# A change to a kernel

A Trainium2 kernel in raw Bass for eight cores. Each change is traced through the code before it is run; then its result is given, and at the end why.

## The inputs

From the reference program:

~~~python
D_MODEL = 1024
BATCH = 16
SEQ = 2048
DEPTH = 2
EPS = 1e-6
POOL_WINDOWS = (2, 4, 8, 16)
POOL_GROUPS = 4
POOL_DH = D_MODEL // 8
POOL_WIDTH = POOL_GROUPS * POOL_DH
CONV_WIDTH = D_MODEL // 2
CONV_K = 3
AB_IN = POOL_WIDTH + 3 * CONV_WIDTH
AB_OUT = POOL_WIDTH + CONV_WIDTH
SGU_CHUNK = 128
SGU_GROUPS = 4
SGU_DH = D_MODEL // 8
SGU_WIDTH = SGU_GROUPS * SGU_DH
SB_HEADS = 8
SB_DH = 64
SB_WIDTH = SB_HEADS * SB_DH
SB_BLOCK = 128
CD_IN = 2 * SGU_WIDTH + 3 * SB_WIDTH
CD_OUT = SGU_WIDTH + SB_WIDTH
D_FF = 4 * D_MODEL
N_AB = (DEPTH + 1) // 2
N_CD = DEPTH // 2
kernel_name = 'hybrid_pool_conv_sgu_stickbreak_trunk'
def setup_inputs(seed: int = 0) -> dict:
    key = jax.random.key(seed)
    ks = jax.random.split(key, 20)
    nrm = jax.random.normal
    f32 = jnp.float32
    res_scale = 1.0 / math.sqrt(2 * DEPTH)
    return {
        'x': nrm(ks[0], (BATCH, SEQ, D_MODEL), f32),
        'mix_norm_g': 1.0 + 0.01 * nrm(ks[1], (DEPTH, D_MODEL), f32),
        'mlp_norm_g': 1.0 + 0.01 * nrm(ks[2], (DEPTH, D_MODEL), f32),
        'ab_w_in': nrm(ks[3], (N_AB, D_MODEL, AB_IN), f32) * D_MODEL ** -0.5,
        'pool_w': nrm(ks[4], (N_AB, POOL_GROUPS, POOL_DH, POOL_DH), f32) * POOL_DH ** -0.5,
        'pool_scale': 1.0 + 0.02 * nrm(ks[5], (N_AB, POOL_GROUPS, POOL_DH), f32),
        'conv_w': nrm(ks[6], (N_AB, CONV_K, CONV_WIDTH), f32) * CONV_K ** -0.5,
        'conv_b': 0.01 * nrm(ks[7], (N_AB, CONV_WIDTH), f32),
        'ab_w_out': nrm(ks[8], (N_AB, AB_OUT, D_MODEL), f32) * AB_OUT ** -0.5 * res_scale,
        'cd_w_in': nrm(ks[9], (N_CD, D_MODEL, CD_IN), f32) * D_MODEL ** -0.5,
        'sgu_norm_g': 1.0 + 0.01 * nrm(ks[10], (N_CD, SGU_WIDTH), f32),
        'sgu_norm_b': 0.01 * nrm(ks[11], (N_CD, SGU_WIDTH), f32),
        'sgu_w': nrm(ks[12], (N_CD, SGU_GROUPS, SGU_CHUNK, SGU_CHUNK), f32) * SGU_CHUNK ** -0.5,
        'sgu_b': 1.0 + 0.01 * nrm(ks[13], (N_CD, SGU_GROUPS, SGU_CHUNK), f32),
        'cd_w_out': nrm(ks[14], (N_CD, CD_OUT, D_MODEL), f32) * CD_OUT ** -0.5 * res_scale,
        'mlp_w1': nrm(ks[15], (DEPTH, D_MODEL, D_FF), f32) * D_MODEL ** -0.5,
        'mlp_w2': nrm(ks[16], (DEPTH, D_FF, D_MODEL), f32) * D_FF ** -0.5 * res_scale,
        'final_norm_g': 1.0 + 0.01 * nrm(ks[17], (D_MODEL,), f32),
    }
~~~

## The kernel

This version passes the check below. Parts that the changes do not touch are left out, as marked.

~~~python
import contextlib
import numpy as np
import concourse.bass as bass
import concourse.mybir as mybir
from concourse.bass_utils import run_bass_kernel_spmd
F32 = mybir.dt.float32
BF16 = mybir.dt.bfloat16
AF = mybir.ActivationFunctionType
ALU = mybir.AluOpType
NCORES = 8
SEQ = 2048
D = 1024
NSEQ = 2
EPS = 1e-6
NEG = -30000.0
ENGS = ("pe", "act", "dve", "pool", "sp")
# ... lines 17 to 51 left out
    def __init__(self):
        self.w = None
        self.rs = []
class Op:
    __slots__ = ("eng", "fn", "deps", "dma", "dur", "lat", "nbytes", "idx", "late", "start", "end",
                 "sig", "chan", "val", "val2", "vc", "waits", "succ", "npend", "ready", "aset", "boost")
SEMLAT = 0.12
# ... lines 59 to 66 stand in the diff
    def alias(self, new, old):
        pend = []
        for t in old:
            if t.w is not None:
                pend.append(t.w)
            pend.extend(t.rs)
        pend = list(dict.fromkeys(pend))
        for t in new:
            t.rs = t.rs + pend
    def op(self, eng, fn, rd=(), wr=(), dur=0.1, dma=None, nbytes=0, lat=0.0, aset=None, boost=0.0):
        o = Op()
        o.boost = boost
        o.eng = eng
        o.fn = fn
        o.dma = dma
        o.dur = dur
        o.lat = lat
        o.nbytes = nbytes
        o.aset = aset
        o.idx = len(self.ops)
        o.sig = dma is not None
        deps = {}
        for t in rd:
            if t.w is not None:
                deps[t.w] = 1
        for t in wr:
            if t.w is not None:
                deps[t.w] = 1
            for r in t.rs:
                deps[r] = 1
        o.deps = list(deps)
        for t in rd:
            t.rs.append(o)
        for t in wr:
            t.w = o
            t.rs = []
        self.ops.append(o)
        return o
    def order(self):
# ... lines 106 to 120 left out
        for o in reversed(ops):
            extra = o.dur if o.eng == "pe" else o.dur * STRETCH + SLACK
            if o.dma is not None:
                extra += DMA_FIX + 2.0 * o.nbytes / 1e6 / DMA_RATE
            extra += o.lat
# ... lines 126 to 141 left out
        while len(out) < n:
            best = None
            for e in ENGS:
# ... lines 145 to 148 left out
                else:
                    continue
                if best is None or s < best[0]:
# ... lines 152 to 160 left out
            if o.aset is not None and o.aset != aset:
                if aset is not None:
                    d += 1.4
                aset = o.aset
            free[e] = s + d
            end = s + d
            if o.dma is not None:
                dma_free = max(dma_free, s + d + 0.5) + o.nbytes / 1e6 / DMA_RATE
                end = dma_free + DMA_FIX
            end += o.lat
            o.end = end
# ... lines 172 to 177 stand in the diff
                    x.ready = r
                x.npend -= 1
                if x.npend == 0:
                    heap_push(ready[x.eng], (x.ready, x.idx))
        self.seq = out
        return out
    def place_waits(self):
# ... lines 185 to 187 left out
        by = {e: [] for e in ENGS}
        for o in self.seq:
            if o.dma is not None:
                g = gen.get(o.dma, 0) + 1
                gen[o.dma] = g
                o.chan = ("dma", o.dma)
# ... lines 194 to 201 left out
            for d in sorted(o.deps, key=lambda d: -d.end):
                if o.eng == "pe" and d.eng == "pe" and d.dma is None:
                    continue
                if c.get(d.chan, -1) >= d.val:
                    continue
# ... lines 207 to 212 left out
            o.waits = list(best.values())
# ... lines 214 to 216 left out
        self.by = by
        self.dma_keys = list(gen)
        for e in ENGS:
            k = 0
            for o in by[e]:
                if o.dma is None and o.sig:
                    k += 1
                    o.val2 = k
    def prepare(self, nc, st, finals):
        esem = {e: st.enter_context(nc.semaphore("s_" + e)) for e in ENGS}
        dsem = {k: st.enter_context(nc.semaphore("d_%d" % i)) for i, k in enumerate(self.dma_keys)}
        def semval(d):
            if d.dma is not None:
                return dsem[d.dma], 16 * d.val
            return esem[d.eng], d.val2
        def run(name, eng):
            for o in self.by[name]:
# ... lines 234 to 237 left out
                if o.dma is not None:
                    ins.then_inc(dsem[o.dma], 16)
                elif o.sig:
                    ins.then_inc(esem[name], 1)
        def wait_for(eng, d):
            s, v = semval(d)
            eng.wait_ge(s, v)
# ... lines 245 to 251 left out
class GOp:
    __slots__ = ("eng", "fn", "waits", "dma", "chan", "val", "sig", "vc", "idx", "val2")
class GSched:
# ... lines 255 to 259 left out
    def alias(self, new_lts, old_lts):
        pend = []
        for t in old_lts:
            if t.w is not None:
                pend.append(t.w)
            pend.extend(t.rs)
        for t in new_lts:
            t.rs = list(t.rs) + pend
    def op(self, eng, fn, reads=(), writes=(), dma_key=None):
        o = GOp()
        o.eng = eng
        o.fn = fn
        o.dma = dma_key is not None
        o.sig = o.dma
        o.idx = len(self.ops[eng])
        deps = []
        for t in reads:
            if t.w is not None:
                deps.append(t.w)
        for t in writes:
            if t.w is not None:
# ... lines 281 to 283 left out
        waits = []
        for d in deps:
            if (not d.dma) and (not o.dma) and d.eng == "pe" and eng == "pe":
                continue
            if cur.get(d.chan, -1) >= d.val:
                continue
# ... lines 290 to 298 left out
        o.waits = list(best.values())
        if o.dma:
            g = self.dma_gen.get(dma_key, 0) + 1
            self.dma_gen[dma_key] = g
            o.chan = ("dma", dma_key)
# ... lines 304 to 357 left out
def _prep_weights(inp):
# ... lines 359 to 401 left out
    cf = np.concatenate([
        gv, rc.reshape(128, 64),
        np.tile(inp["sgu_norm_g"][0].reshape(1, 512), (128, 1)),
        np.tile(inp["sgu_norm_b"][0].reshape(1, 512), (128, 1)),
        np.tile(inp["sgu_b"][0].reshape(1, 512), (128, 1)),
        np.full((128, 512), -0.5, np.float32),
# ... lines 408 to 419 left out
    sg = np.concatenate([wT, tril], axis=1).astype(np.float32)
    return dict(wblk=wblk, wmov=wmov, cf=cf, cb=cb, sg=sg)
def _prep_new(inp):
    def col(v, n):
        return v.reshape(n, 128).T
    cf = np.zeros((128, 144), np.float32)
# ... lines 426 to 437 left out
    bsb = np.ascontiguousarray(np.broadcast_to(inp["sgu_b"][0].reshape(1, 512), (128, 512))).astype(np.float32)
# ... lines 439 to 445 left out
class GeneralBuilder:
# ... lines 447 to 449 left out
        self.S = GSched(nc)
        self.xT, self.wblk, self.wmov, self.cf_d, self.cb_d, self.sg_d, self.oT = dram
# ... lines 452 to 457 left out
        self.blk_use = 0
        self.bank_rr = 0
    def sb(self, name, shape, dt, off=None):
# ... lines 461 to 463 left out
        nbytes = n * (4 if dt == F32 else 2)
        nbytes = (nbytes + 31) // 32 * 32
# ... lines 466 to 475 left out
        self.xn, _ = self.sb("xn", [128, 8, SEQ], BF16)
        self.mix, _ = self.sb("mix", [128, 8, SEQ], BF16)
        self.wring, _ = self.sb("wring", [128, GRING, 1024], BF16)
        self.cf, _ = self.sb("cfs", [128, 2176], F32)
        self.cb, _ = self.sb("cbs", [128, 1152], BF16)
        self.wmt, _ = self.sb("wmt", [128, 512], BF16)
        self.ms, _ = self.sb("ms", [128, 2, 512], F32)
# ... lines 483 to 519 left out
        self.sgst, o = self.sb("sgst", [128, 1024], F32, off=o)
# ... lines 521 to 577 left out
        self.S.alias([t for t in cur if t not in keep], old)
# ... lines 579 to 623 left out
        S = self.S
# ... lines 625 to 631 left out
    def load_x(self, s):
        for t in range(4):
            for c in range(8):
                ts = slice(t * 512, (t + 1) * 512)
                self.S.op("sp", (lambda c, ts: (lambda e: e.dma_start(
                    out=self.hT[:, c, ts], in_=self.xT[s, c * 128:(c + 1) * 128, ts])))(c, ts),
                          writes=[self.L_h[c][t]], dma_key=("h", c, t))
    def rmsnorm(self, gcol, final_seq=None):
        S = self.S
        hT, ms, cf = self.hT, self.ms, self.cf
# ... lines 642 to 647 left out
        for t in range(4):
# ... lines 649 to 655 left out
            S.op("act", (lambda bi, m: (lambda e: e.activation(out=ms[:, m, :], in_=self.bank_ap(bi), func=AF.Ln,
                                                               scale=1.0 / D, bias=cf[:, 60:61])))(bi, m),
                 reads=[self.L_bank[bi], self.L_cf], writes=[self.L_ms[m]])
            S.op("act", (lambda m: (lambda e: e.activation(out=ms[:, m, :], in_=ms[:, m, :], func=AF.Exp,
                                                           scale=-0.5)))(m),
# ... lines 661 to 687 left out
        S = self.S
# ... lines 689 to 709 left out
    def layer0(self):
        S = self.S
        cf = self.cf
# ... lines 713 to 735 left out
        for i in range(4):
# ... lines 737 to 772 left out
            while d < wdw:
                dst = (PX1, PX2)[k % 2]
# ... lines 775 to 797 left out
    def layer1(self):
        S = self.S
        cf = self.cf
# ... lines 801 to 812 left out
        bsb = cf[:, 1152:1664]
# ... lines 814 to 938 left out
    def att_item(self, a, ln, h, Tq, b, zi, avb):
        S = self.S
# ... lines 941 to 981 left out
        def st2():
            rd = L_q + L_k + [self.L_cb, L_Lp] + ([] if first else [L_Cs])
            S.op("pe", lambda pe: zmm(pe, True), reads=rd, writes=L_z)
# ... lines 985 to 1004 left out
    def build(self, st):
        self.blk_total = self.nseq * NBLK
        self.setup()
        for s in range(self.nseq):
            assert self.blk_use == s * NBLK
            self.load_x(s)
# ... lines 1011 to 1013 left out
        return self.S.prepare(st, final_waits=self.out_ops)
class Builder:
    def __init__(self, wseq=None):
        nc = self.nc = bass.Bass("TRN2", target_bir_lowering=False)
        self.S = Sched()
# ... lines 1019 to 1021 left out
        self.cf_d = nc.dram_tensor("cf", [128, 2176], F32, kind="ExternalInput").ap()
        self.cb_d = nc.dram_tensor("cb", [128, 1152], F32, kind="ExternalInput").ap()
        self.sg_d = nc.dram_tensor("sg", [128, 1024], F32, kind="ExternalInput").ap()
        self.ncf_d = nc.dram_tensor("ncf", [128, 144], F32, kind="ExternalInput").ap()
        self.bsb_d = nc.dram_tensor("bsb", [128, 512], F32, kind="ExternalInput").ap()
        self.ncb_d = nc.dram_tensor("ncb", [128, 1408], F32, kind="ExternalInput").ap()
        self.oT = nc.dram_tensor("oT", [NSEQ, D, SEQ], F32, kind="ExternalOutput").ap()
# ... lines 1029 to 1031 left out
        self.recording = wseq is None
        self.wseq = [] if wseq is None else wseq
        self.blk_next = 0
        self.blk_use = 0
        self.blk_free = 0
        self.rr = {}
        self.finals = []
        self.alloc()
    def sb(self, name, shape, dt, at=None):
# ... lines 1041 to 1043 left out
        nbytes = (n * (2 if dt == BF16 else 4) + 31) // 32 * 32
        if at is None:
            at = self.off
            self.off += nbytes
            assert self.off <= self.lim, (name, self.off)
        return self.nc.alloc_sbuf_tensor_at(name, list(shape), dt, offset=at), at, at + nbytes
    def alloc(self):
        nc = self.nc
        new = self.sb
        self.h = [new("h%d" % s, [128, 2, 8, 512], F32)[0] for s in range(2)]
        xn = [new("xn%d" % s, [128, 2, 8, 512], BF16) for s in range(2)]
        self.xn = [x[0] for x in xn]
        hid = [new("hid%d" % i, [128, 2, 8, 512], BF16) for i in range(2)]
        self.hid = [x[0] for x in hid]
        mx = [new("mix%d" % i, [128, 2, 8, 512], BF16) for i in range(2)]
        self.mx = [x[0] for x in mx]
        self.ring = new("ring", [128, RING, 1024], BF16)[0]
        self.Kh = [new("Kh%d" % s, [128, 4, 256], BF16)[0] for s in range(2)]
        self.Vh = [new("Vh%d" % s, [128, 2, 512], BF16)[0] for s in range(2)]
        self.cf = new("cfs", [128, 144], F32)[0]
        self.R = new("R", [128, 4, 128], F32)[0]
        self.cb = new("cbs", [128, 1408], BF16)[0]
# ... lines 1066 to 1072 stand in the diff
        self.prh = [new("prh%d" % s, [128, 4, 2], F32)[0] for s in range(2)]
        self.pah = [new("pah%d" % s, [128, 4, 16], F32)[0] for s in range(2)]
        self.AT = [new("AT%d" % i, [128, 6, 128], BF16)[0] for i in range(NAT)]
        self.st6 = new("st6", [128, 8, 8], F32)[0]
        at = mx[1][1]
        self.K, _, at = new("K", [128, 4, 1024], BF16, at=at)
        self.V, _, at = new("V", [128, 8, 512], BF16, at=at)
        at = hid[0][1]
        self.XB, _, at = new("XB", [128, 1024], F32, at=at)
        self.PR, _, at = new("PR", [128, 1026], F32, at=at)
        self.Y, _, at = new("Y", [128, 1024], F32, at=at)
        self.PA, _, at = new("PA", [128, 1040], F32, at=at)
        self.X1, _, at = new("X1", [128, 1040], F32, at=at)
        self.X2, _, at = new("X2", [128, 1040], F32, at=at)
# ... lines 1087 to 1093 stand in the diff
        self.stg = [[], []]
        for s in range(2):
            at = xn[s][1]
            for j in range(2):
                self.keep[s][j], _, at = new("keep%d%d" % (s, j), [128, 768], F32, at=at)
                self.C[s][j], _, at = new("C%d%d" % (s, j), [128, 768], F32, at=at)
                self.A[s][j], _, at = new("A%d%d" % (s, j), [128, 768], BF16, at=at)
            assert at <= xn[s][2]
            for j in range(8):
                self.stg[s].append(new("stg%d%d" % (s, j), [128, 512], F32, at=xn[s][1] + j * 2048)[0])
        self.t_h = [[[T() for c in range(8)] for t in range(2)] for s in range(2)]
        self.t_xn = [[[T() for c in range(8)] for t in range(2)] for s in range(2)]
        self.t_hid = [[[T() for c in range(8)] for t in range(2)] for i in range(2)]
        self.t_mx = [[[T() for c in range(8)] for t in range(2)] for i in range(2)]
# ... lines 1108 to 1110 left out
        self.t_cf, self.t_R, self.t_cb, self.t_wmt, self.t_fl, self.t_sg, self.t_ones = T(), T(), T(), T(), T(), T(), T()
        self.t_ms = [T(), T()]
# ... lines 1113 to 1127 left out
    def mx_all(self, i):
        return [x for t in self.t_mx[i] for x in t]
# ... lines 1130 to 1133 left out
    def kv_all(self):
        return [x for a in self.t_K for x in a] + self.t_V
    def att_all(self):
        return self.t_keep + self.t_C + self.t_A
    def bank(self, kind):
        l = BANKS[kind]
        i = self.rr.get(kind, 0)
        self.rr[kind] = i + 1
        return l[i % len(l)]
# ... lines 1143 to 1149 stand in the diff
            src = self.wblk[b] if kind == 0 else self.wmov[b][:, j * 1024:(j + 1) * 1024]
            self.S.op("pool", (lambda slot, src: (lambda e: e.dma_start(out=self.ring[:, slot, :], in_=src)))(slot, src),
                      rd=gate, wr=[self.t_ring[slot]], dur=0.55, dma=("ring", slot), nbytes=230000)
            self.blk_next += 1
    def take(self, key):
        if self.recording:
            self.wseq.append(key)
        self.prefetch()
        assert self.wseq[self.blk_use] == key
        slot = self.blk_use % RING
        self.blk_use += 1
        return slot
    def release(self):
        self.blk_free = self.blk_use
        self.prefetch()
    def mms(self, out, pairs, rd, wr, dur, skip=False):
# ... lines 1166 to 1172 left out
        return self.S.op("pe", fn, rd=rd, wr=wr, dur=dur)
    def acc(self, out, l, r, start, stop, rd, wr, dur=0.22):
        return self.S.op("pe", lambda e: e.matmul(out, lhsT=l, rhs=r, start=start, stop=stop), rd=rd, wr=wr, dur=dur)
    def act(self, out, in_, func, rd, wr, n, aset=None, **kw):
        return self.S.op("act", lambda e: e.activation(out=out, in_=in_, func=func, **kw), rd=rd, wr=wr,
                         dur=0.17 + n * 0.00083, aset=aset)
    def tt(self, eng, out, a, b, op, rd, wr, dur):
        return self.S.op(eng, lambda e: e.tensor_tensor(out=out, in0=a, in1=b, op=op), rd=rd, wr=wr, dur=dur)
    def stt(self, out, a, sc, b, op0, op1, rd, wr, dur=0.8, eng="dve"):
        return self.S.op(eng, lambda e: e.scalar_tensor_tensor(out=out, in0=a, scalar=sc, in1=b, op0=op0, op1=op1),
                         rd=rd, wr=wr, dur=dur)
    def ts(self, eng, out, a, s1, s2, op0, op1, rd, wr, dur):
        kw = {} if op1 is None else {"op1": op1}
        return self.S.op(eng, lambda e: e.tensor_scalar(out=out, in0=a, scalar1=s1, scalar2=s2, op0=op0, **kw),
                         rd=rd, wr=wr, dur=dur)
    def cp(self, eng, out, a, rd, wr, dur):
        return self.S.op(eng, lambda e: e.tensor_copy(out=out, in_=a), rd=rd, wr=wr, dur=dur)
    def proj(self, key, src, t_src, evac, tiles=(0, 1), fine=False):
        slot = self.take(key)
        tr = self.t_ring[slot]
        for t in tiles:
            bi = self.bank("g")
            if fine:
# ... lines 1196 to 1199 left out
                continue
            pairs = [(self.ring[:, slot, k * 128:(k + 1) * 128], src[:, t, k, :]) for k in range(8)]
            self.mms(self.bap(bi), pairs, [tr] + list(t_src[t]), [self.t_bank[bi]], MM8)
            evac(t, bi)
        self.release()
    def setup(self):
        S = self.S
# ... lines 1207 to 1237 stand in the diff
        steps = []
        def squares(q):
            def f():
                r = range(q * 4, q * 4 + 4)
                self.act(xn[:, t, q * 4:q * 4 + 4, :], h[:, t, q * 4:q * 4 + 4, :], AF.Square,
                         [th[c] for c in r], [tx[c] for c in r], 2048)
            return f
        st = {}
        def sums():
            self.tt("dve", xn[:, t, 0:4, :], xn[:, t, 0:4, :], xn[:, t, 4:8, :], ALU.add, tx, tx[0:4], 1.22)
            self.tt("dve", xn[:, t, 0:2, :], xn[:, t, 0:2, :], xn[:, t, 2:4, :], ALU.add, tx[0:4], tx[0:2], 0.69)
            self.tt("dve", xn[:, t, 0, :], xn[:, t, 0, :], xn[:, t, 1, :], ALU.add, tx[0:2], tx[0:1], 0.43)
        def rstd():
            bi = self.bank("n")
            if fine:
                for c in range(8):
                    self.acc(self.bap(bi), self.ones[:], xn[:, t, c, :], c == 0, c == 7, [tx[c], self.t_ones], [self.t_bank[bi]])
            else:
                self.mms(self.bap(bi), [(self.ones[:], xn[:, t, 0, :])], [tx[0], self.t_ones], [self.t_bank[bi]], 0.3)
            m = self.rr.get("ms", 0) % 2
            self.rr["ms"] = m + 1
            st["m"] = m
            self.act(self.ms[m][:], self.bap(bi), AF.Ln, [self.t_bank[bi], self.t_cf], [self.t_ms[m]], 512, aset="ln",
                     scale=1.0 / D, bias=self.cf[:, 60:61])
            self.act(self.ms[m][:], self.ms[m][:], AF.Exp, [self.t_ms[m]], [self.t_ms[m]], 512, aset="ln", scale=-0.5)
        def apply(c0, c1):
            def f():
                m = st["m"]
                for c in range(c0, c1):
                    g = self.cf[:, gcol + c:gcol + c + 1]
                    if final is None:
                        self.stt(xn[:, t, c, :], h[:, t, c, :], g, self.ms[m][:], ALU.mult, ALU.mult,
                                 [th[c], self.t_ms[m], self.t_cf], [tx[c]])
# ... lines 1271 to 1276 stand in the diff
                        self.finals.append(S.op("sp", (lambda dst, j: (lambda e: e.dma_start(out=dst, in_=self.stg[s][j][:])))(dst, j),
# ... lines 1278 to 1284 stand in the diff
    def norm(self, s, gcol, final=None):
        return self.norm_tile(s, 0, gcol, final) + self.norm_tile(s, 1, gcol, final)
    def layer0_in(self, s, p, m, tiles=(0, 1), first=True, last=True):
        S = self.S
        mx, tm = self.mx[m], self.t_mx[m]
        xn, tx = self.xn[s], self.t_xn[s]
        cf = self.cf
        XB, PR, Y, PA, X1, X2, pb = self.XB, self.PR, self.Y, self.PA, self.X1, self.X2, self.pb
        t0 = tiles[0]
        W = 512 * len(tiles)
        fw = W / 1024.0
        fresh = p == 0 and t0 == 0
        more = p == 0 or tiles[-1] == 0
        def begin():
# ... lines 1299 to 1305 stand in the diff
                    bi = self.bank("pool")
                    c = (t - t0) * 512
                    self.mms(self.bap(bi), [(self.cb[:, 128 + g * 128:256 + g * 128], pb[:, c:c + 512])],
                             [self.t_cb, self.t_pb], [self.t_bank[bi]], 0.25)
                    self.act(mx[:, t, g, :], self.bap(bi), AF.Copy, [self.t_bank[bi], self.t_cf], [tm[t][g]], 512,
                             scale=cf[:, 40 + g:41 + g])
            return f
        def xb_step(i):
            def f():
                if i == 0:
                    begin()
                def ev(t, bi):
                    c = (t - t0) * 512
                    self.act(XB[:, c:c + 512], self.bap(bi), AF.Copy, [self.t_bank[bi]], [self.t_XB[t - t0]], 512)
                self.proj((0, 4 * i, 0), xn, tx, ev, tiles, fine=fresh and i == 0)
            return f
        def gc_step(i):
            def f():
                if fresh:
                    S.op("pool", lambda e: e.memset(PR[:, 0:2], 0.0), wr=[self.t_PR], dur=0.1)
                else:
                    self.cp("pool", PR[:, 0:2], self.prh[s][:, i, :], [self.t_prh[s][i]], [self.t_PR], 0.3)
                def ev(t, bi):
                    c = (t - t0) * 512
                    self.tt("dve", PR[:, 2 + c:514 + c], self.bap(bi), XB[:, c:c + 512], ALU.mult,
                            [self.t_bank[bi], self.t_XB[t - t0]], [self.t_PR], 0.69)
                self.proj((0, 4 * i + 1, 0), xn, tx, ev, tiles)
                w0, w1, w2 = (cf[:, 44 + k * 4 + i:45 + k * 4 + i] for k in range(3))
                b = cf[:, 56 + i:57 + i]
                self.act(Y[:, 0:W], PR[:, 2:2 + W], AF.Identity, [self.t_PR, self.t_cf], [self.t_Y], W, scale=w2, bias=b)
                self.stt(Y[:, 0:W], PR[:, 1:1 + W], w1, Y[:, 0:W], ALU.mult, ALU.add, [self.t_PR, self.t_Y, self.t_cf],
                         [self.t_Y], 0.15 + 1.15 * fw)
                self.stt(Y[:, 0:W], PR[:, 0:W], w0, Y[:, 0:W], ALU.mult, ALU.add, [self.t_PR, self.t_Y, self.t_cf],
                         [self.t_Y], 0.15 + 1.15 * fw)
                if more:
                    self.cp("pool", self.prh[s][:, i, :], PR[:, W:W + 2], [self.t_PR], [self.t_prh[s][i]], 0.35)
            return f
        def gb_step(i):
            def f():
                def ev(t, bi):
                    c = (t - t0) * 512
                    self.tt("dve", mx[:, t, 4 + i, :], self.bap(bi), Y[:, c:c + 512], ALU.mult,
                            [self.t_bank[bi], self.t_Y], [tm[t][4 + i]], 0.69)
                self.proj((0, 4 * i + 2, 0), xn, tx, ev, tiles)
                if i > 0:
                    pool_mm(4 - i)()
            return f
        def a_step(i):
            def f():
                g = 3 - i
                wdw = 2 ** (g + 1)
                if fresh:
                    S.op("pool", lambda e: e.memset(PA[:, 0:16], 0.0), wr=[self.t_PA[2]], dur=0.1)
                else:
                    self.cp("pool", PA[:, 0:16], self.pah[s][:, g, :], [self.t_pah[s][g]], [self.t_PA[2]], 0.37)
                def ev(t, bi):
                    c = (t - t0) * 512
                    self.act(PA[:, 16 + c:528 + c], self.bap(bi), AF.Copy, [self.t_bank[bi]], [self.t_PA[t - t0]], 512)
                self.proj((0, 4 * i + 3, 0), xn, tx, ev, tiles)
                tPA = self.t_PA[0:len(tiles)] + [self.t_PA[2]]
                src, tsrc = PA, tPA
                d = 1
                k = 0
                while d < wdw:
                    dst, td = ((X1, self.t_X1), (X2, self.t_X2))[k % 2]
                    k += 1
                    lo = 2 * d
                    self.tt("pool", dst[:, lo:16 + W], src[:, lo:16 + W], src[:, lo - d:16 + W - d], ALU.add, list(tsrc),
                            [td], 0.15 + 1.9 * fw)
                    src, tsrc = dst, [td]
                    d *= 2
                tmp, tt_ = ((X2, self.t_X2), (X1, self.t_X1))[(k - 1) % 2]
                self.stt(pb[:, 0:W], src[:, 16:16 + W], 1.0 / wdw, PA[:, 16:16 + W], ALU.mult, ALU.subtract,
                         list(tsrc) + tPA, [self.t_pb], 0.15 + 1.07 * fw)
                if fresh:
                    self.tt("dve", tmp[:, 16:32], src[:, 16:32], cf[:, 80 + g * 16:96 + g * 16], ALU.mult,
                            list(tsrc) + [self.t_cf], [tt_], 0.16)
                    self.tt("dve", pb[:, 0:16], tmp[:, 16:32], PA[:, 16:32], ALU.subtract, [tt_] + tPA,
                            [self.t_pb], 0.16)
                if more:
                    self.cp("pool", self.pah[s][:, g, :], PA[:, W:W + 16], tPA, [self.t_pah[s][g]], 0.35)
# ... lines 1387 to 1390 left out
        def end():
            pool_mm(0)()
            if last:
                S.alias(self.hid_all(0) + self.hid_all(1), self.conv_all())
        return steps, end
    def resid(self, s, c):
        def ev(t, bi):
            self.tt("dve", self.h[s][:, t, c, :], self.bap(bi), self.h[s][:, t, c, :], ALU.add,
                    [self.t_bank[bi], self.t_h[s][t][c]], [self.t_h[s][t][c]], 0.69)
        return ev
    def out_proj(self, s, l, m):
        base = 16 if l == 0 else 100
        return [(lambda c: (lambda: self.proj((0, base + c, 0), self.mx[m], self.t_mx[m], self.resid(s, c))))(c)
                for c in range(8)]
    def down_tiles(self, s, l, q):
# ... lines 1406 to 1408 left out
        def step(t, c):
            def f():
                if t == 0:
                    slots.append(self.take((0, base + q * 16 + 8 + c, 0)))
                slot = slots[c]
                bi = self.bank("g")
                pairs = [(self.ring[:, slot, k * 128:(k + 1) * 128], hd[:, t, k, :]) for k in range(8)]
                self.mms(self.bap(bi), pairs, [self.t_ring[slot]] + list(td[t]), [self.t_bank[bi]], MM8)
                self.resid(s, c)(t, bi)
                if t == 1:
                    self.blk_free += 1
                    self.prefetch()
            return f
        return [step(0, c) for c in range(8)], [step(1, c) for c in range(8)]
    def mlp(self, s, l):
        base = 24 if l == 0 else 108
        xn, tx = self.xn[s], self.t_xn[s]
        def up(q, j):
            def f():
                hd, td = self.hid[q % 2], self.t_hid[q % 2]
                def ev(t, bi):
                    tb = self.t_bank[bi]
                    self.act(self.bap(bi), self.bap(bi), AF.Relu, [tb], [tb], 450)
                    self.act(hd[:, t, j, :], self.bap(bi), AF.Square, [tb], [td[t][j]], 512)
                self.proj((0, base + q * 16 + j, 0), xn, tx, ev)
            return f
        def down(q, c):
            def f():
                self.proj((0, base + q * 16 + 8 + c, 0), self.hid[q % 2], self.t_hid[q % 2], self.resid(s, c))
# ... lines 1438 to 1442 left out
    def layer1_in(self, s, p):
        S = self.S
        mx, tm = self.mx[0], self.t_mx[0]
        xn, tx = self.xn[s], self.t_xn[s]
        cf = self.cf
# ... lines 1448 to 1450 left out
                def f():
                    if n == 0:
                        for j in range(4):
                            slots.append(self.take((1, which, j)))
                    t = n // 4
                    c0 = (n % 4) * 128
                    bi = self.bank("g")
                    pairs = [(xn[:, t, k, c0:c0 + 128], self.ring[:, slots[k // 2], (k % 2) * 512:(k % 2) * 512 + 512])
                             for k in range(8)]
                    self.mms(self.bap(bi), pairs, [self.t_ring[x] for x in slots] + tx[t], [self.t_bank[bi]], MM8)
                    evac(n, bi)
                    if n == 7:
                        self.release()
# ... lines 1464 to 1487 left out
        def gate(t, g):
            def f():
                bi = self.bank("n")
                tb = self.t_bank[bi]
                ba = self.bap(bi)
                def fn(pe):
                    ins = None
                    for n in range(4):
                        ins = pe.matmul(ba[:, n * 128:(n + 1) * 128], lhsT=self.vnb[:, t * 4 + n, g * 128:(g + 1) * 128],
                                        rhs=self.wmt[:, g * 128:(g + 1) * 128], start=True, stop=True, skip_group_check=True)
                    return ins
                S.op("pe", fn, rd=[self.t_vnb[t * 4 + n] for n in range(4)] + [self.t_wmt], wr=[tb], dur=0.3)
                b3 = ba.rearrange("p (n t) -> p n t", n=4)
                self.stt(b3, b3, cf[:, 61 + g:62 + g], self.R[:, g:g + 1, :].broadcast_to([128, 4, 128]), ALU.mult, ALU.add,
                         [tb, self.t_cf, self.t_R], [tb], 0.75)
                self.tt("dve", mx[:, t, g, :], ba, mx[:, t, g, :], ALU.mult, [tb, tm[t][g]], [tm[t][g]], 0.69)
# ... lines 1504 to 1514 left out
        def last():
            for f in gates:
                f()
            S.alias(self.hid_all(1), self.t_vnb)
        return steps, last
    def attention(self, s, p):
        S = self.S
        mx, tm = self.mx[0], self.t_mx[0]
# ... lines 1523 to 1526 left out
        def begin():
            S.alias(self.att_all(), self.xn_all(s))
            for j in range(2):
                S.op("pool", (lambda j: (lambda e: e.memset(self.A[s][j][:], 0.0)))(j), wr=[self.t_A[j]], dur=0.75)
        def unit(a, t, qb):
            def f():
# ... lines 1533 to 1551 left out
                def fz(pe):
                    ins = None
                    for lo, hi, src in segs:
                        for hh in range(2):
                            hp = slice(hh * 64, hh * 64 + 64)
                            ins = pe.matmul(self.bap(zb[hh])[:, lo:hi], lhsT=mx[hp, t, 4 + a, qb * 128:(qb + 1) * 128],
# ... lines 1558 to 1560 left out
                S.op("pe", fz, rd=rk + [tm[t][4 + a]], wr=zt, dur=0.35)
                z2 = self.ps[zb[0] // 2][:].rearrange("p (b n) -> p b n", b=2)
                k2 = keep[:].rearrange("p (b n) -> p b n", b=2)
                self.act(k2[:, :, c0:384], z2[:, :, c0:384], AF.Sigmoid, zt, [tk], 2 * (384 - c0), aset="sig", scale=-0.125)
                if c0 == 0:
                    S.op("dve", lambda e: e.tensor_tensor_scan(out=C[:, ::-1], data0=keep[:, ::-1], data1=floor[:, ::-1],
                                                               initial=1.0, op0=ALU.mult, op1=ALU.max),
                         rd=[tk, self.t_cb], wr=[tC], dur=1.75)
                else:
                    for hh in range(2):
                        lo, hi = hh * 384 + c0, hh * 384 + 384
                        S.op("dve", (lambda lo, hi: (lambda e: e.tensor_tensor_scan(
                            out=C[:, lo:hi][:, ::-1], data0=keep[:, lo:hi][:, ::-1], data1=floor[:, lo:hi][:, ::-1],
                            initial=1.0, op0=ALU.mult, op1=ALU.max)))(lo, hi),
                             rd=[tk, self.t_cb], wr=[tC], dur=0.2 + 0.0021 * (hi - lo))
                C2 = C[:].rearrange("p (b n) -> p b n", b=2)
                A2 = A[:].rearrange("p (b n) -> p b n", b=2)
                if gi > 2:
                    self.nfl = self.rr.get("fl", 0)
                    self.rr["fl"] = self.nfl + 2
                    fo = self.flags[:, self.nfl:self.nfl + 2].rearrange("p (b n) -> p b n", b=2)
                    self.cp("pool", fo, C2[:, :, 0:1], [tC], [self.t_fl], 0.5)
                self.tt("dve", A2[:, :, c0:383], C2[:, :, c0 + 1:384], C2[:, :, c0:383], ALU.subtract, [tC], [tA],
# ... lines 1584 to 1586 left out
                S.op("sp", lambda e: e.dma_start_transpose(out=self.AT[ai][:], in_=A[:]), rd=[tA], wr=[self.t_AT[ai]],
                     dur=1.4, dma=("AT", ai), nbytes=300000, lat=1.2)
# ... lines 1589 to 1603 left out
                S.op("pe", fv, rd=rv + [self.t_AT[ai]], wr=[self.t_bank[pb]], dur=0.4)
                if qb == 3:
                    self.cp("dve", mx[:, t, 4 + a, :], self.bap(pb), [self.t_bank[pb]], [tm[t][4 + a]], 0.69)
# ... lines 1607 to 1612 left out
        def end():
# ... lines 1614 to 1616 left out
            S.alias(self.xn_all(s), self.att_all())
        steps.append(end)
        return steps
    def weave(self, main, side, upto=1.0, after=0.0):
        n = len(main)
        m = len(side)
        done = 0
        for i, f in enumerate(main):
            f()
            x = ((i + 1) / n - after) / (upto - after)
            want = min(m, max(0, int(m * x + 1e-9)))
            while done < want:
                side[done]()
                done += 1
        for g in side[done:]:
            g()
    def program(self):
        self.setup()
        for p in range(2):
            if p == 0:
                for f in self.norm_tile(0, 0, 0, fine=True):
                    f()
                ma, ea = self.layer0_in(0, 0, 0, (0,), True, False)
# ... lines 1640 to 1651 stand in the diff
                           + self.norm_tile(1, 0, 0) + self.norm_tile(1, 1, 0))
                l0()
                ma, ea = self.layer0_in(1, 1, 1, (0,), True, False)
                mb, eb = self.layer0_in(1, 1, 1, (1,), False, True)
                self.weave(ma[:8] + self.out_proj(0, 0, 0) + ma[8:], [])
                ea()
                self.weave(mb, self.norm(0, 8))
                eb()
            self.weave(self.mlp(0, 0), [])
            self.weave(self.out_proj(1, 0, 1), self.norm(0, 16))
            i0, e0 = self.layer1_in(0, p)
            self.weave(i0, self.norm(1, 8), upto=0.7)
            e0()
            self.weave(self.mlp(1, 0), self.attention(0, p), upto=0.75)
            self.weave(self.out_proj(0, 1, 0), self.norm(1, 16))
            i1, e1 = self.layer1_in(1, p)
# ... lines 1668 to 1676 stand in the diff
                side = self.norm(0, 32, final=1)
            self.weave(self.mlp(1, 1)[:56], side)
            d0, d1 = self.down_tiles(1, 1, 3)
            self.weave(d0, [])
            if p == 0:
                self.weave(d1, self.norm_tile(1, 0, 32, final=0) + [lambda: self.load_x(1, 1, (0,))])
            else:
                self.weave(d1, self.norm_tile(1, 0, 32, final=1))
        for f in self.norm_tile(1, 1, 32, final=1, fine=True):
            f()
        self.flag()
    def flag(self):
        S = self.S
        n = self.rr["fl"]
        t2, t3, t4 = T(), T(), T()
        S.op("dve", lambda e: e.tensor_reduce(out=self.fl2[:, 0:1], in_=self.flags[:, 0:n], axis=mybir.AxisListType.X, op=ALU.max),
             rd=[self.t_fl], wr=[t2], dur=0.4)
# ... lines 1694 to 1696 left out
        self.flag_op = self.cp("dve", self.fl4[:, 0:1], self.bap(bi)[:, 0:1], [self.t_bank[bi]], [t4], 0.1)
        self.flag_op.sig = True
    def build(self):
        nc = self.nc
        S = self.S
        S.order()
        S.place_waits()
        with contextlib.ExitStack() as st:
            run, wait_for = S.prepare(nc, st, self.finals)
            gbar = st.enter_context(nc.semaphore("gbar"))
            dram = (self.xT, self.wblk, self.wmov, self.cf_d, self.cb_d, self.sg_d, self.oT)
            general = GeneralBuilder(nc, dram, self.ps).build(st)
            block = st.enter_context(nc.Block())
# ... lines 1710 to 1720 stand in the diff
                        eng.wait_ge(gbar, 1)
                        general(name, eng)
                return f
            block.tensor(body("pe"))
            block.scalar(body("act"))
            block.vector(body("dve"))
            block.gpsimd(body("pool"))
            block.sync(body("sp"))
# ... lines 1729 to 1736 left out
def kernel(**inputs):
# ... lines 1738 to 1750 left out
    res = run_bass_kernel_spmd(nc, in_maps, core_ids=list(range(NCORES)))
    out = np.empty((NCORES * NSEQ, SEQ, D), np.float32)
    for c in range(NCORES):
        out[c * NSEQ:(c + 1) * NSEQ] = res.results[c]["oT"].transpose(0, 2, 1)
    return out
~~~

## The check

Each version is built for the chip and then run in the instruction-level simulator with its race detector on. The run must end, and the outputs must be finite and agree with the reference within bounds. A version can fail by a data race, a semaphore race, a deadlock, NaN or inf, wrong values, a read of memory that it has not written, or a refusal by the build. The simulator fills memory that was never written with NaN and refuses most reads of bytes that still belong to an earlier tile. The race detector takes semaphore waits and drains, with what follows from them, as order. Queue order serves between TensorE's matmuls and transposes, except in the row-tile case below; on another engine it does not order a compute instruction's write after an earlier compute instruction's read, whatever the distance. It also counts as data races, when nothing orders them, two engines on one PSUM bank and 32-partition quadrant, reads included; two matmuls from different row tiles of one tiling mode into one bank and quadrant; and two Pool instructions in which different Q7 cores both read or both write the same 16 partitions, the cores being counted from each operand's start partition. A wait on an engine's compute instruction covers its earlier compute instructions. Most reads of SBUF or PSUM bytes last written under another tensor's name are refused, padding included.

## Change 1, to the kernel above

~~~diff
--- before.py
+++ after.py
@@ -59,8 +59,10 @@
 SLACK = 0.3
 STRETCH = 1.3
 MARGIN = 0.6
+DMARGIN = 5.0
+AMARGIN = 1.5
 DMA_FIX = 2.8
-DMA_RATE = 0.25
+DMA_RATE = 0.23
 class Sched:
     def __init__(self):
         self.ops = []
@@ -172,6 +174,8 @@
             out.append(o)
             for x in o.succ:
                 r = end + SEMLAT
+                if o.dma is not None and x.dma is None and o.eng == "sp":
+                    r += DMARGIN if o.lat == 0.0 else AMARGIN
                 if x.eng == "pe":
                     r = end if e == "pe" else r + MARGIN
                 if r > x.ready:
@@ -1066,7 +1070,7 @@
         self.wmt = new("wmt", [128, 512], BF16)[0]
         self.ones = new("ones", [128, 128], BF16)[0]
         self.ms = [new("ms%d" % i, [128, 512], F32)[0] for i in range(2)]
-        self.flags = new("flags", [128, 256], F32)[0]
+        self.flags = new("flags", [128, 208], F32)[0]
         self.fl2 = new("fl2", [128, 8], F32)[0]
         self.fl3 = new("fl3", [128, 2], BF16)[0]
         self.fl4 = new("fl4", [128, 2], mybir.dt.int32)[0]
@@ -1087,7 +1091,7 @@
         self.pb, _, at = new("pb", [128, 1024], BF16, at=at)
         assert at <= hid[1][2]
         self.vnb = new("vnb", [128, 8, 512], BF16, at=hid[1][1])[0]
-        self.sgst = new("sgst", [128, 1024], F32, at=mx[1][1])[0]
+        self.sgst = new("sgst", [128, 1024], F32)[0]
         self.keep = [[None, None], [None, None]]
         self.C = [[None, None], [None, None]]
         self.A = [[None, None], [None, None]]
@@ -1143,7 +1147,7 @@
     def bap(self, i):
         return self.ps[i // 2][:, (i % 2) * 512:(i % 2) * 512 + 512]
     def prefetch(self):
-        gate = [self.t_h[0][0][6]] if self.blk_use == 0 else []
+        gate = [self.t_h[0][0][4]] if self.blk_use == 0 else []
         while not self.recording and self.blk_next < len(self.wseq) and self.blk_next < self.blk_free + RING:
             slot = self.blk_next % RING
             kind, b, j = self.wseq[self.blk_next]
@@ -1207,31 +1211,31 @@
         S.op("dve", lambda e: e.memset(self.ones[:], 1.0), wr=[self.t_ones], dur=0.1)
         S.op("sp", lambda e: e.dma_start(out=self.cf[:], in_=self.ncf_d), wr=[self.t_cf], dur=0.4, dma="cf", nbytes=73728,
              boost=1000.0)
-        self.load_x(0, 0)
+        self.load_x(0, 0, (0,))
         self.prefetch()
+        self.load_x(0, 0, (1,), [self.t_h[0][0][7]])
         S.op("pool", lambda e: e.dma_start(out=self.cb[:], in_=self.ncb_d), rd=[self.t_h[0][1][7]], wr=[self.t_cb], dur=0.55,
              dma="cb", nbytes=300000)
-        S.op("sp", lambda e: e.dma_start(out=self.sgst[:], in_=self.sg_d), wr=[self.t_sg], dur=0.4, dma="sg", nbytes=524288)
-        S.op("sp", lambda e: e.dma_start(out=self.R[:].rearrange("p g t -> p (g t)"), in_=self.bsb_d), wr=[self.t_R],
-             dur=0.4, dma="bsb", nbytes=262144)
         for i in range(NAT):
             S.op("pool", (lambda i: (lambda e: e.memset(self.AT[i][:], 0.0)))(i), wr=[self.t_AT[i]], dur=0.75)
     def setup2(self):
         S = self.S
+        S.op("sp", lambda e: e.dma_start(out=self.sgst[:], in_=self.sg_d), wr=[self.t_sg], dur=0.4, dma="sg", nbytes=524288)
+        S.op("sp", lambda e: e.dma_start(out=self.R[:].rearrange("p g t -> p (g t)"), in_=self.bsb_d), wr=[self.t_R],
+             dur=0.4, dma="bsb", nbytes=262144)
         self.tt("dve", self.wmt[:], self.sgst[:, 0:512], self.sgst[:, 512:1024], ALU.mult, [self.t_sg], [self.t_wmt], 0.7)
-        S.alias(self.mx_all(1), [self.t_sg])
         bi = self.bank("n")
         self.mms(self.bap(bi), [(self.ones[:], self.wmt[:])], [self.t_ones, self.t_wmt], [self.t_bank[bi]], 0.3)
         ba = self.bap(bi)
         for g in range(4):
             self.stt(self.R[:, g, :], ba[:, g * 128:(g + 1) * 128], self.cf[:, 65 + g:66 + g], self.R[:, g, :],
                      ALU.mult, ALU.add, [self.t_bank[bi], self.t_cf, self.t_R], [self.t_R], 0.35)
-    def load_x(self, s, p, tiles=(0, 1)):
+    def load_x(self, s, p, tiles=(0, 1), after=()):
         for t in tiles:
             for c in range(8):
                 src = self.xT[s, c * 128:(c + 1) * 128, p * 1024 + t * 512:p * 1024 + (t + 1) * 512]
                 self.S.op("sp", (lambda t, c, src: (lambda e: e.dma_start(out=self.h[s][:, t, c, :], in_=src)))(t, c, src),
-                          wr=[self.t_h[s][t][c]], dur=0.45, dma=("h", s, t, c), nbytes=262144)
+                          rd=list(after), wr=[self.t_h[s][t][c]], dur=0.45, dma=("h", s, t, c), nbytes=262144)
     def norm_tile(self, s, t, gcol, final=None, fine=False):
         S = self.S
         h, xn, th, tx = self.h[s], self.xn[s], self.t_h[s][t], self.t_xn[s][t]
@@ -1271,6 +1275,13 @@
                     else:
                         j = t * 4 + c % 4
                         tw = tx[2 * (c % 4):2 * (c % 4) + 2]
+                        if fine:
+                            self.tt("pool" if c % 3 == 2 else "dve", h[:, t, c, :], h[:, t, c, :], self.ms[m][:], ALU.mult,
+                                    [th[c], self.t_ms[m]], [th[c]], 1.05 if c % 3 == 2 else 0.72)
+                            dst = self.oT[s, c * 128:(c + 1) * 128, final * 1024 + t * 512:final * 1024 + (t + 1) * 512]
+                            self.finals.append(S.op("act" if c % 2 else "sp", (lambda dst, c: (lambda e: e.dma_start(
+                                out=dst, in_=h[:, t, c, :])))(dst, c), rd=[th[c]], dur=0.4, dma=("outf", c), nbytes=262144))
+                            continue
                         self.stt(self.stg[s][j][:], h[:, t, c, :], g, self.ms[m][:], ALU.mult, ALU.mult,
                                  [th[c], self.t_ms[m], self.t_cf], tw, dur=0.86)
                         dst = self.oT[s, c * 128:(c + 1) * 128, final * 1024 + t * 512:final * 1024 + (t + 1) * 512]
@@ -1278,7 +1289,12 @@
                                                 rd=tw, dur=0.4, dma=("out", s, j), nbytes=262144))
             return f
         def square(c):
-            return lambda: self.act(xn[:, t, c, :], h[:, t, c, :], AF.Square, [th[c]], [tx[c]], 512)
+            def f():
+                self.act(xn[:, t, c, :], h[:, t, c, :], AF.Square, [th[c]], [tx[c]], 512)
+                if final is not None:
+                    self.act(h[:, t, c, :], h[:, t, c, :], AF.Copy, [th[c], self.t_cf], [th[c]], 512,
+                             scale=self.cf[:, gcol + c:gcol + c + 1])
+            return f
         if fine:
             return [square(c) for c in range(8)] + [rstd, apply(0, 4), apply(4, 8)]
         return [squares(0), squares(1), sums, rstd, apply(0, 4), apply(4, 8)]
@@ -1299,7 +1315,7 @@
             if first:
                 S.alias(self.conv_all(), self.hid_all(0) + self.hid_all(1))
                 if m == 1:
-                    S.alias(self.mx_all(1), self.kv_all() + [self.t_sg])
+                    S.alias(self.mx_all(1), self.kv_all())
         def pool_mm(g):
             def f():
                 for t in tiles:
@@ -1640,12 +1656,13 @@
                 mb, eb = self.layer0_in(0, 0, 0, (1,), False, True)
                 self.weave(ma, self.norm_tile(0, 1, 0), upto=0.5)
                 ea()
-                self.weave(mb, [self.setup2, lambda: self.load_x(1, 0)] + self.norm(1, 0))
+                self.weave(mb, [lambda: self.load_x(1, 0, (0, 1), [self.t_mx[0][0][4]])] + self.norm(1, 0))
                 eb()
                 m1, l1 = self.layer0_in(1, 0, 1)
                 self.weave(m1[:8] + self.out_proj(0, 0, 0), [])
                 self.weave(m1[8:], self.norm(0, 8))
                 l1()
+                self.setup2()
             else:
                 m0, l0 = self.layer0_in(0, 1, 0)
                 self.weave(m0, self.norm_tile(1, 1, 32, final=0) + [lambda: self.load_x(1, 1, (1,))]
@@ -1668,9 +1685,9 @@
             self.weave(i1, self.norm(0, 24), upto=0.7)
             e1()
             m = self.mlp(0, 1)
-            self.weave(m[:32], self.attention(1, p), upto=0.85)
+            self.weave(m[:40], self.attention(1, p), upto=0.75)
             self.weave(self.out_proj(1, 1, 0), [])
-            self.weave(m[32:], self.norm(1, 24), upto=0.5)
+            self.weave(m[40:], self.norm(1, 24), upto=0.5)
             if p == 0:
                 side = self.norm(0, 32, final=0) + [lambda: self.load_x(0, 1)] + self.norm(0, 0)
             else:
@@ -1710,11 +1727,11 @@
             def body(name):
                 def f(eng):
                     run(name, eng)
+                    wait_for(eng, self.flag_op)
+                    far = eng.value_load(self.fl4[0:1, 0:1])
                     if name == "sp":
                         for d in self.finals:
                             wait_for(eng, d)
-                    wait_for(eng, self.flag_op)
-                    far = eng.value_load(self.fl4[0:1, 0:1])
                     with eng.If(far != 0):
                         if name == "sp":
                             eng.sem_inc(gbar, 1)
~~~

### Trace

1. Hunks in order.
   - Constants: `DMARGIN`, `AMARGIN`, `DMA_RATE`.
   - `order`: ready times after sp DMAs move.
   - `flags` shrinks from 256 to 208 columns.
   - `sgst` leaves `mx[1]`'s bytes for its own 4096 bytes per partition.
   - `prefetch`: the gate tile becomes `t_h[0][0][4]`.
   - `setup`: the tile-0 and tile-1 loads are split; the `sg` and `bsb` loads move to `setup2`, which loses an alias.
   - `load_x` takes `after`.
   - Fine final norm: gain applied in `square`, product in place in `h`, DMAs `("outf", c)` from sp and act.
   - `begin`: `t_sg` leaves an alias.
   - `program`: `setup2` moves after `l1()`, the `h[1]` load is gated, and the cut in `m` goes from 32 to 40.
   - Tail: the flag wait and `value_load` precede the wait on `finals`.

2. Scheduler. Does the new margin break order? It changes only `r`, hence `x.ready`. An op is still pushed only when `x.npend == 0`, so `self.seq` stays topological, and each engine runs its list in that order. `o.end`, which sorts deps in `place_waits`, does not get the margin. No cycle can come from it.

3. `flags`. Is 208 enough? Each unit with `gi > 2` takes two columns. A sequence has 2048/128 = 16 query blocks, so `gi` runs 0 to 15 if it counts them (its definition is left out). That gives 13 flagged blocks, times 4 values of `a`, times 2 sequences = 104 units = 208 columns. The last unit takes `flags[:, 206:208]`. `flag` reduces `0:n` with n = 208, all of it written. It fits exactly.

4. Space. Growth is 4096 − 192 = 3904 bytes. Printed persistent parts:
   - `h`, `xn`, `hid`, `mx`: 65536 + 3·32768 = 163840.
   - `Kh` and `Vh` 8192, `cf` 576, `R` 2048, `cb` 2816.
   - `wmt` 1024, `ones` 256, `ms` 4096, `flags` 832, three small flag buffers 96.
   - `prh` 64, `pah` 512, `st6` 256, `sgst` 4096.

   The sum is 188704. `RING`·2048 and `NAT`·1536 come on top; `RING`, `NAT` and `self.lim` are left out, so the total cannot be formed. About 24 KiB remains below 208 KiB. This stays an open risk of a build refusal.

5. `sgst` aliasing. Removed: `S.alias(self.mx_all(1), [self.t_sg])` and `t_sg` in `begin`. They kept `mx[1]` writes behind the `sgst` reader. With `at` absent, `sgst` owns its bytes, so no access to `mx[1]`, `K` or `V` meets it. `self.kv_all()` remains for the true overlap. The only reader, the `wmt` product, reads `t_sg`, written by the `sg` DMA under the same name.

6. `setup2` after `l1()`. Are `wmt` and `R` read before it? The printed readers are in `gate` of `layer1_in`, first called after `mlp(0, 0)` and `out_proj(1, 0, 1)`. In `setup2` the DMAs precede the `tt`, the matmul and the `stt` ops, which carry `t_sg`, `t_wmt`, `t_bank[bi]`, `t_R`. `gate` then reads `t_R` and `t_wmt`. It is in time, and the bank is tracked by its `T`.

7. Loads. `load_x(0, 0, (1,), [self.t_h[0][0][7]])` comes after the tile-0 load, so `.w` is a DMA to wait on. The weight gate reads `t_h[0][0][4]`, written before `prefetch`. The `cb` load still follows creation of `t_h[0][1][7]`. For sequence 1, `t_mx[0][0][4]` is written in `gb_step(0)` of `ma`, which is traced to the end before `mb`. The load is the first side item of `mb`, ahead of `norm(1, 0)`. Adding these DMAs to `rs` only delays later writers. Could a cycle arise? Every dependency points to an earlier op, so none.

8. The cut at 40. `mlp` steps use `proj`, which takes and releases its ring slot within one step, so no slot is held across the cut. `wseq` is recorded and replayed in the same new order. Attention(1, p) puts `keep`, `C` and `A` in `xn[1]`; `mlp(0, 1)` reads `xn[0]` and `hid`. The eight extra steps therefore meet none of attention's printed buffers. `out_proj(1, 1, 0)` still follows all of attention, and `norm(1, 24)` follows it. The split closes.

9. Fine final norm, arithmetic. For chunk c, `Square` reads raw `h` into `xn`, then `Copy` with `scale=cf[:, gcol+c]` rewrites `h`. Could the gain enter the sum of squares? `Copy` reads and writes `th[c]`, whose reader list holds the `Square`. Skipping a same-engine wait is allowed only for `pe`, so ACT waits for its own earlier instruction. `rstd` sums `xn`, still the raw squares. The result (h·g)·rstd equals the former product. `AF.Copy` with a column scale is the form used in `pool_mm`. The initial fine norm has `final is None` and gets no `Copy`.

10. Fine final norm, engines. For c = 2 and 5 Pool multiplies `h` by `ms`; the rest go to DVE. Both operands and the output are SBUF fp32 starting at partition 0, and the Trainium skill forbids Pool PSUM. The output overwrites the same elements it reads. Each `th[c]` is a separate tile, and `t_ms[m]` is only read there. `Copy` to product carries a cross-engine wait through `th[c]`.

11. Output DMAs. Each reads `th[c]`, so it waits on the product. Odd c issues from act, an HWDGE issuer by the Trainium skill's DMA page. Keys `("outf", c)` are used once each, so no two DMAs in flight share a semaphore. The non-fine path's `("out", s, j)` keys pair c with c+4: the second staged write to `tw` waits for the first DMA, so the second DMA is issued after it. All eight new DMAs are in `self.finals`, which sp waits on. `h[1]` tile 1 is not written afterwards on the fast path. Eight semaphores are added; the full count cannot be formed, but the printed main keys come to below the 256 on the core, of which some are reserved.

12. Stale names. The fine tile no longer writes `stg`; the `Square` writes refill `xn[1]` tile 1 before `rstd` reads it. `stg[1][0:4]` covers bytes 0 to 8191, tile 0 only. No foreign-name read arises.

13. Tail. Every engine waits on `flag_op` (a signalled DVE copy) and loads `fl4`. Sp then waits on `finals` before the `If` and before `sem_inc(gbar, 1)`. The general path still cannot start on sp, or release the others, before the outputs land. The move loses no order.

14. Weighing. No race, cycle or wrong value follows from the printed lines. The riskiest new access is the in-place rewrite of `h` by ACT after `Square`; it is closed by the reader dependency in `op` and the unskipped same-engine wait in `place_waits`. What remains is the space assertion with hidden constants, where the exact trim of `flags` suggests a fitted layout. The forecast is a pass.

Verdict before the run: it passes the check (chance of passing: 82 in 100).

### Result

The version passed the check. It also gave the right result on a Trainium2 chip.

## Why change 1 passed

A near version failed with a semaphore race:

~~~text
SemaphoreRace: SP (I-57230) waits for semaphore $169 d_64 >= 48, which can be met by Activation (I-37436) (incremented it to 48) and also by Activation (I-37438) (incremented it to 64): on hardware the wait may pass after either.
~~~

From that version to this one:

~~~diff
--- before.py
+++ after.py
@@ -1281,5 +1281,5 @@
                             dst = self.oT[s, c * 128:(c + 1) * 128, final * 1024 + t * 512:final * 1024 + (t + 1) * 512]
                             self.finals.append(S.op("act" if c % 2 else "sp", (lambda dst, c: (lambda e: e.dma_start(
-                                out=dst, in_=h[:, t, c, :])))(dst, c), rd=[th[c]], dur=0.4, dma=("out", s, j), nbytes=262144))
+                                out=dst, in_=h[:, t, c, :])))(dst, c), rd=[th[c]], dur=0.4, dma=("outf", c), nbytes=262144))
                             continue
                         self.stt(self.stg[s][j][:], h[:, t, c, :], g, self.ms[m][:], ALU.mult, ALU.mult,
~~~

The riskiest place is the fine final norm's output DMAs, eight transfers that only `self.finals` waits for. The line that keeps them right is `dma=("outf", c)`: the key is used once per chunk, because only the last fine call has `final` set. Each semaphore therefore sees one increment of 16, and its wait has one source.

The near version differs only in that key, `dma=("out", s, j)`, with `j = t * 4 + c % 4`. Chunks c and c+4 then share a semaphore. `norm_tile(1, 1, 32, final=0)` had already used each such key twice (16, 32), so the fine DMAs bring it to 48 and 64. That is the message: `d_64 >= 48`, met by I-37436 and I-37438, both on Activation because c and c+4 have equal parity and odd c issues from act, so the pair is c = 1, 5 or c = 3, 7.

In the staged path the pair shares `tw`: the second `stt` waits for the first DMA. The fine path has only `rd=[th[c]]`, different tiles, so nothing orders the pair.

The deciding rule, from the message and the Trainium skill's DMA page: two DMAs in flight may not share a semaphore on which a wait counts only one of them, and issue order on one queue is not completion order. SP's wait for 48 could otherwise pass before its own output landed, although the wait for 64 in the same loop over `finals` covers both; no chip run of the near version is shown.

The trace in hindsight. Step 11 decided it: "no two DMAs in flight share a semaphore", together with its account of how the staged keys are ordered through `tw`. The recount agrees: 188704 bytes, 104 units giving 208 columns, and Pool chunks 2 and 5. Step 3 rested on the left-out definition of `gi`, and step 4 on the left-out `RING`, `NAT` and `self.lim`. The result settles the space doubt and the semaphore count, since the build accepted both.

To carry over. When a change sends DMAs down a path without the shared staging buffer that ordered them, check whether any two that can be in flight together still share a semaphore on which a wait counts only one of them, even when one engine issues both.
